# A change to a kernel

A Trainium2 kernel in raw Bass for eight cores. Each change is traced through the code before it is run; then its result is given, and at the end why.

## The inputs

From the reference program:

~~~python
D_MODEL = 1024
BATCH = 8
SEQ = 4096
DEPTH = 1
MEM_LEN = 256
MIX_WIDTH = D_MODEL
CONV_CH = MIX_WIDTH // 2
CONV_WIDTH = 31
CONV_PAD = CONV_WIDTH // 2
HEAD_DIM = 64
ATTN_CH = MIX_WIDTH - CONV_CH
N_Q_HEADS = ATTN_CH // HEAD_DIM
N_KV_HEADS = max(N_Q_HEADS // 4, 1)
KV_CH = N_KV_HEADS * HEAD_DIM
WINDOW = 128
BLOCK = 128
ROPE_THETA = 10000.0
MEM_HEADS = 4
MEM_HEAD_DIM = D_MODEL // MEM_HEADS
D_FF = -(-8 * D_MODEL // (3 * 256)) * 256
IN_COLS = 2 * CONV_CH + ATTN_CH + 2 * KV_CH
EPS = 1e-6
kernel_name = "hybrid_conformer_swa_encoder_block"
def setup_inputs(seed: int = 0) -> dict:
    key = jax.random.key(seed)
    ks = jax.random.split(key, 24)
    L = DEPTH
    def nrm(k, shape, scale):
        return jax.random.normal(k, shape, jnp.float32) * scale
    def gain(k, shape):
        return 1.0 + 0.05 * jax.random.normal(k, shape, jnp.float32)
    return {
        "x": nrm(ks[0], (BATCH, SEQ, D_MODEL), 1.0),
        "mem": nrm(ks[1], (BATCH, MEM_LEN, D_MODEL), 1.0),
        "g_mix": gain(ks[2], (L, D_MODEL)),
        "w_in": nrm(ks[3], (L, D_MODEL, IN_COLS), D_MODEL ** -0.5),
        "b_in": nrm(ks[4], (L, IN_COLS), 0.02),
        "w_dw": nrm(ks[5], (L, CONV_WIDTH, CONV_CH), CONV_WIDTH ** -0.5),
        "b_dw": nrm(ks[6], (L, CONV_CH), 0.02),
        "g_conv_ln": gain(ks[7], (L, CONV_CH)),
        "b_conv_ln": nrm(ks[8], (L, CONV_CH), 0.02),
        "attn_sink": nrm(ks[9], (L, N_Q_HEADS), 0.5),
        "w_out": nrm(ks[10], (L, MIX_WIDTH, D_MODEL), MIX_WIDTH ** -0.5),
        "b_out": nrm(ks[11], (L, D_MODEL), 0.02),
        "g_mem_q": gain(ks[12], (L, D_MODEL)),
        "g_mem_kv": gain(ks[13], (L, D_MODEL)),
        "w_mem_q": nrm(ks[14], (L, D_MODEL, D_MODEL), D_MODEL ** -0.5),
        "w_mem_kv": nrm(ks[15], (L, D_MODEL, 2 * D_MODEL), D_MODEL ** -0.5),
        "w_mem_o": nrm(ks[16], (L, D_MODEL, D_MODEL), D_MODEL ** -0.5),
        "g_ffn": gain(ks[17], (L, D_MODEL)),
        "w_gate": nrm(ks[18], (L, D_MODEL, D_FF), D_MODEL ** -0.5),
        "w_up": nrm(ks[19], (L, D_MODEL, D_FF), D_MODEL ** -0.5),
        "w_down": nrm(ks[20], (L, D_FF, D_MODEL), D_FF ** -0.5),
        "g_final": gain(ks[21], (D_MODEL,)),
    }
~~~

## The kernel

This version passes the check below. Parts that the changes do not touch are left out, as marked.

~~~python
import numpy as np
import concourse.bass as bass
import concourse.mybir as mybir
from concourse.bass_utils import run_bass_kernel_spmd
F32 = mybir.dt.float32
BF16 = mybir.dt.bfloat16
AF = mybir.ActivationFunctionType
ALU = mybir.AluOpType
P = 128
S = 4096
D = 1024
KC = 8
T = 512
NG = S // T
NB = S // P
# ... lines 16 to 19 left out
class Atom:
    __slots__ = ("w", "r")
    def __init__(self):
        self.w = ()
        self.r = []
class Buf:
    def __init__(self, atoms=None, excl=False):
        self.atoms = atoms if atoms is not None else [Atom()]
        self.excl = excl
def bufs(n):
    return [Buf() for _ in range(n)]
class DmaSem:
    def __init__(self, nc, name, group=False):
        self.sem = nc.alloc_semaphore(name)
        self.count = 0
        self.last = None
        self.group = group
class Op:
    __slots__ = ("e", "idx", "fn", "deps", "dma", "me", "waits", "signal", "cost", "nbytes", "n", "slack", "rank", "ready", "left", "succ", "start")
class Sched:
    ENG = ["pe", "act", "dve", "pool", "sp"]
    NEAR = {"pe": 0, "act": 1 << 30, "dve": 1 << 30, "pool": 1 << 30, "sp": 0}
    COST = {"pe": 1.0, "act": 0.6, "dve": 0.69, "pool": 0.6, "sp": 0.1}
    ISSUE = {"sp": 0.32, "act": 0.1, "pool": 0.6}
    LAT = {"pe": 0.3, "act": 0.12, "dve": 0.12, "pool": 0.15, "sp": 0.1}
    def __init__(self, nc):
        self.nc = nc
        self.eng = {"pe": nc.tensor, "act": nc.scalar, "dve": nc.vector, "pool": nc.gpsimd, "sp": nc.sync}
        self.ops = []
        self.bias = 0
        self.sems = {e: nc.alloc_semaphore("prog_" + e) for e in self.ENG}
    def op(self, e, fn, reads=(), writes=(), dma=None, cost=None, nbytes=0, after=(), touch=(), slack=0.0):
        xr = [b for b in reads if b.excl and b not in writes]
        if xr:
            writes = list(writes) + xr
            reads = [b for b in reads if not b.excl]
        deps = set(after)
        for b in reads:
            for a in b.atoms:
                deps.update(a.w)
        for b in writes:
            for a in b.atoms:
                deps.update(a.w)
                deps.update(a.r)
        o = Op()
        o.e = e
        o.fn = fn
        o.dma = dma
        o.cost = self.COST[e] if cost is None else cost
        o.nbytes = nbytes
        o.slack = slack
        o.rank = len(self.ops) + self.bias
        if dma is not None:
            o.cost = self.ISSUE[e]
            if dma.last is not None and not dma.group:
                deps.add(dma.last)
            dma.last = o
        o.deps = deps
        o.waits = []
        o.signal = False
        o.n = len(self.ops)
        self.ops.append(o)
        for b in list(reads) + list(touch):
            for a in b.atoms:
                a.r.append(o)
        for b in writes:
            for a in b.atoms:
                a.w = (o,)
                a.r = []
        return o
    def arrange(self):
        for o in self.ops:
# ... lines 92 to 94 left out
        for o in self.ops:
            for d in o.deps:
                d.succ.append(o)
        free = {e: 0.0 for e in self.ENG}
        queue = {"pool": 0.0, "hw": 0.0}
        wait = {e: [] for e in self.ENG}
        for o in self.ops:
            if o.left == 0:
                wait[o.e].append(o)
        for _ in range(len(self.ops)):
            t, e = min((max(free[e], min(o.ready for o in wait[e])), e) for e in self.ENG if wait[e])
            o = min((o for o in wait[e] if o.ready <= t), key=lambda z: z.rank)
# ... lines 107 to 111 left out
            else:
# ... lines 113 to 116 left out
                queue[q] = t0 + o.nbytes / rate
                end = queue[q] + 2.0
            for s in o.succ:
# ... lines 120 to 122 left out
                if s.left == 0:
                    s.ready += s.slack
                    wait[s.e].append(s)
        self.ops.sort(key=lambda z: (z.start, z.n))
    def finalize(self):
        self.arrange()
        count = {e: 0 for e in self.ENG}
        for o in self.ops:
# ... lines 131 to 138 left out
        targets = set()
        for o in self.ops:
# ... lines 141 to 145 left out
        for o in self.ops:
            if o.dma is None:
                opmap[(o.e, o.idx)] = o
        for o in self.ops:
            kn = known[o.e]
            need = {}
            for dep in sorted(o.deps, key=lambda z: z.n):
# ... lines 153 to 168 left out
            for k, v in need.items():
                o.waits.append((k, v))
                if kn.get(k, -1) < v:
                    kn[k] = v
                if isinstance(k, str):
                    opmap[(k, v)].signal = True
                    sn = snap.get((k, v))
                    if sn is not None:
                        for kk, vv in sn.items():
                            if kn.get(kk, -1) < vv:
                                kn[kk] = vv
# ... lines 180 to 186 left out
        for o in self.ops:
# ... lines 188 to 191 left out
        for o in self.ops:
            eng = self.eng[o.e]
            for k, v in o.waits:
                if isinstance(k, str):
                    eng.wait_ge(self.sems[k], rank[(k, v)])
                else:
                    eng.wait_ge(k.sem, v)
                nw += 1
            ins = o.fn()
            if o.dma is not None:
                ins.then_inc(o.dma.sem, 16)
            elif o.signal:
                ins.then_inc(self.sems[o.e], 1)
        self.stats = dict(n_ops=len(self.ops), n_waits=nw, signals=cnt, end=max(o.start for o in self.ops))
    def final_wait(self, e, dsems):
        eng = self.eng[e]
        for ds in dsems:
            if ds.count > 0:
                eng.wait_ge(ds.sem, ds.count)
NW = 42
WS = 98
NPAD = 15 + S + 35
ARENA_KB = 199
# ... lines 215 to 220 left out
def build_program():
    nc = bass.Bass("TRN2", target_bir_lowering=False)
    sc = Sched(nc)
    def dram_in(name, shape, dt=F32):
        return nc.dram_tensor(name, list(shape), dt, kind="ExternalInput").ap()
    def dram_tmp(name, shape, dt):
        return nc.dram_tensor(name, list(shape), dt, kind="Internal").ap()
    x_d = dram_in("x", [S, D])
    mem_d = dram_in("mem", [MEM, D])
    w_in_d = dram_in("w_in", [P, KC, 1792])
    b_in_d = dram_in("b_in", [1792])
    w_dw_d = dram_in("w_dw", [31, 512])
    b_dw_d = dram_in("b_dw", [512])
    vec_d = dram_in("vecs", [P, 40])
    sink_d = dram_in("attn_sink", [8])
    b_out_d = dram_in("b_out", [D])
    g_fin_d = dram_in("g_final", [D])
    w_out_d = dram_in("w_out", [P, KC * D])
    wmem_d = dram_in("w_memory", [8, P, 4096])
    gu_d = dram_in("w_gate_up", [11, P, 4096])
    wd_d = dram_in("w_down", [2, P, NFC * 512])
    rope_d = dram_in("rope", [NG, P, 4, 2, 64])
    ident_d = dram_in("c_ident", [P, P])
# ... lines 244 to 250 stand in the diff
    s_v = dram_tmp("s_v", [NPAD, 512], BF16)
# ... lines 252 to 258 stand in the diff
    ones_pad = sb("ones_pad", [P, P], BF16)
    bout_pad = sb("bout_pad", [P, D], BF16)
    mask = sb("mask", [P, 384], BF16)
    gfin = sb("gfin", [P, D], F32)
    vecs = sb("vecs_sb", [P, 40], F32)
    vech = sb("vech", [P, 8], F32)
    sink = sb("sink_sb", [P, 8], F32)
    nsink = sb("nsink", [P, 8], F32)
    mhalf = sb("mhalf", [P, 4], F32)
    NSTAT = 8
    stats = [sb("stat%d" % i, [P, 4], F32) for i in range(NSTAT)]
# ... lines 270 to 274 left out
    cb = Buf()
    cb2 = Buf()
    arena = sb("arena", [P, ARENA_KB * 512], BF16)
    atoms = [Atom() for _ in range(ARENA_KB * 2)]
# ... lines 279 to 286 left out
    def reg(off, nkb, dt, *shape):
        return view(off, nkb, dt, shape), Buf(atoms[int(off * 2):int((off + nkb) * 2)])
    def fresh(off, nkb):
        a = Atom()
        for b_ in atoms[int(off * 2):int((off + nkb) * 2)]:
            a.r.extend(b_.w)
            a.r.extend(b_.r)
        a.r = sorted(set(a.r), key=lambda z: z.n)
        return Buf([a])
    NBANK = 8
    banks = [nc.alloc_psum_tensor("bank%d" % i, [P, 512], F32) for i in range(NBANK)]
    bank_b = [Buf(excl=True) for _ in range(NBANK)]
    rot = {}
    flags = {}
    def take(key, lo, n):
        i = rot.get(key, 0)
        rot[key] = i + 1
        k = lo + i % n
# ... lines 305 to 314 left out
    def give_f(bk, bkb):
        free_f.append((bk, bkb))
    def give_p(g, bk, bkb):
        if g or ("late" in flags and not any(bkb is bank_b[i] for i in range(4))):
            free_p.append((bk, bkb))
        else:
            free_a.append((bk, bkb))
    def late_banks():
        flags["late"] = 1
        held = list(free_a)
        free_a.clear()
# ... lines 326 to 338 stand in the diff
        def f():
            ins = None
            n = len(pairs)
            for k, (l, r) in enumerate(pairs):
                ins = nc.tensor.matmul(out_ap, l, r, start=(k == 0), stop=(k == n - 1))
            return ins
        return f
    def tr_group(items):
        def f():
            ins = None
            for o, i_ in items:
# ... lines 350 to 355 left out
    def give_stat(st, stb):
        free_stat.append((st, stb))
# ... lines 358 to 368 left out
    csem = DmaSem(nc, "consts", True)
    csem2 = DmaSem(nc, "consts2", True)
    wst, wst_b = reg(167.5, 2, F32, 512)
    wh, wh_b = reg(165, 1, BF16, 512)
    band, band_b = reg(166, 0.5, BF16, 256)
    bpad, bpad_b = reg(159, 3.5, BF16, 1792)
    zt, zt_b = reg(166.5, 1, BF16, 512)
    w_in = [reg(67 + 3.5 * k, 3.5, BF16, 1792) for k in range(KC)]
    T8 = [reg(42 + 12.5 * k, 12.5, BF16, 64, WS) for k in range(2)]
    NX = 5
    xt = [reg(o_, 4, F32, D) for o_ in (95, 99, 103, 107, 111)]
    xt_sem = [DmaSem(nc, "xt%d" % k) for k in range(NX)]
    ropet = [reg(125 + 2 * k, 2, F32, 4, 2, 64) for k in range(2)]
    rope_sem = [DmaSem(nc, "rope%d" % k) for k in range(2)]
    ORDER = list(range(6)) + [NB, NB + 1] + list(range(6, NB))
    POS = {n: k for k, n in enumerate(ORDER)}
    def load_x(k):
        if k >= len(ORDER):
            return
        n = ORDER[k]
        ap, b_ = xt[k % NX]
        src = x_d[n * P:(n + 1) * P, :] if n < NB else mem_d[(n - NB) * P:(n - NB + 1) * P, :]
        dma("sp", ap, src, [], [b_], xt_sem[k % NX], [wop])
    def load_rope(g):
        ap, b_ = ropet[g % 2]
        dma("sp", ap, rope_d[g], [], [b_], rope_sem[g % 2])
    sc.op("dve", lambda: nc.vector.memset(wst, 0.0), writes=[wst_b])
    wsem = DmaSem(nc, "wdw")
    wop = dma("sp", wst[0:31, :], w_dw_d, [], [wst_b], wsem)
    bsem = DmaSem(nc, "band")
    dma("pool", band, band_d, [], [band_b], bsem)
    i1 = dma("pool", ident[:], ident_d, [], [], csem2)
# ... lines 401 to 410 stand in the diff
    sc.op("dve", lambda: nc.vector.memset(ones_pad[:], 0.0), writes=[cb2])
    sc.op("dve", lambda: nc.vector.memset(ones_pad[0:1, :], 1.0), writes=[cb2])
    sc.op("dve", lambda: nc.vector.memset(bout_pad[:], 0.0), writes=[cb2])
    sc.op("dve", lambda: nc.vector.memset(bpad, 0.0), writes=[bpad_b])
    sc.op("dve", lambda: nc.vector.memset(zt, 0.0), writes=[zt_b])
    i2 = dma("pool", mask[:], mask_d, [], [], csem2)
    bisem = DmaSem(nc, "bi")
    dma("pool", bpad[0:1, :], b_in_d.unsqueeze(0), [], [bpad_b], bisem)
    bosem = DmaSem(nc, "bo")
    dma("pool", bout_pad[0:1, :], b_out_d.unsqueeze(0), [], [cb2], bosem)
    id_b = Buf()
    id_b.atoms[0].w = (i1, i2)
    cb.atoms[0].w = (c1, c2)
    sc.op("dve", lambda: nc.vector.tensor_scalar(vech[:], vecs[:, 32:40], 0.5, None, ALU.mult), reads=[cb], writes=[cb2])
    sc.op("dve", lambda: nc.vector.tensor_scalar(nsink[:], sink[:], -1.0, None, ALU.mult), reads=[cb], writes=[cb2])
    v_tile = bufs(NB)
    v_pad = Buf()
    zsem = DmaSem(nc, "zpad", True)
    z1 = dma("sp", s_v[0:15, :], zt[0:15, :], [zt_b], [], zsem)
    z2 = dma("sp", s_v[15 + S:NPAD, :], zt[0:35, :], [zt_b], [], zsem)
    v_pad.atoms[0].w = (z1, z2)
    bdw = gfin
    gfin_b = Buf()
    bdsem = DmaSem(nc, "bdw")
    dma("sp", bdw[:, 0:512], b_dw_d.partition_broadcast(P), [], [gfin_b], bdsem)
    def build_t(e, get):
        ta, tb_ = T8[e % 2]
        done = []
        for k in range(13):
            n = min(8, WS - 8 * k)
# ... lines 441 to 447 left out
            sc.op("pe", f, reads=[band_b, wh_b], writes=[bkb], cost=0.05 + 0.04 * n)
            src = bk[:, 0:64 * n].rearrange("p (t c) -> p c t", c=64)
            dst = ta[:, :, 8 * k:8 * k + n]
            part = Buf()
            part.atoms[0].r = sorted(set(x_ for a in tb_.atoms for x_ in a.r), key=lambda z: z.n)
            if (k % 2 if e < 2 else k % 3 == 2):
                o = sc.op("dve", lambda src=src, dst=dst: nc.vector.tensor_copy(dst, src), reads=[bkb], writes=[part])
            else:
                o = sc.op("act", lambda src=src, dst=dst: nc.scalar.copy(dst, src), reads=[bkb], writes=[part])
            done.append(o)
# ... lines 458 to 465 stand in the diff
    rtA, rtA_b = reg(129, 2.5, F32, 640)
    rtB, rtB_b = reg(131.5, 2.5, F32, 640)
    qrot = [reg(134 + k, 1, BF16, 512) for k in range(2)]
    krot = [reg(136 + 0.5 * k, 0.5, BF16, P) for k in range(2)]
    tht = [reg(137 + 2 * k, 2, F32, 512) for k in range(2)]
    v2t = [reg(141 + k, 1, BF16, 512) for k in range(3)]
    v2_sem = [DmaSem(nc, "v2s%d" % k) for k in range(3)]
    qst = [reg(144 + 4 * k, 4, BF16, 4, T) for k in range(2)]
    kst = [reg(152 + 2 * k, 2, BF16, 2, T) for k in range(2)]
    vst = [reg(156 + 1.5 * k, 1.5, BF16, 4, 192) for k in range(2)]
    st_sem = [[DmaSem(nc, "st%d_%d" % (a_, k)) for k in range(2)] for a_ in range(3)]
    q_g = bufs(NG)
    k_g = bufs(NG)
    vv_g = bufs(NG)
    for k in range(2):
        sc.op("dve", lambda k=k: nc.vector.memset(kst[k][0], 0.0), writes=[kst[k][1]])
        sc.op("dve", lambda k=k: nc.vector.memset(vst[k][0], 0.0), writes=[vst[k][1]])
    casts = []
    scr_b = {}
# ... lines 485 to 492 stand in the diff
        cast(("gu", m), s_gu[m], gu_d[m])
    WDC = [(0, 8), (8, 16), (16, 22)]
    for u in range(2):
        for m, (c0, c1) in enumerate(WDC):
            cast(("wd", u, m), s_wd[u][:, c0 * 512:c1 * 512], wd_d[u][:, c0 * 512:c1 * 512])
    cast_n = [0]
    def next_cast(after):
        k = cast_n[0]
        if k >= len(casts):
# ... lines 502 to 508 stand in the diff
        if k >= len(ORDER):
            return
        st, stb = next_stat()
        xa, xb = xt[k % NX]
        na, nb_ = xnb[k % NXN]
        sq(xa, xb, na, nb_, st, stb)
        rstd(st, stb)
        scaled(na, nb_, xa, xb, st, stb)
        give_stat(st, stb)
    def a_trans(n, ha, hb, gc):
# ... lines 519 to 525 left out
    a_last = [None]
    def a_proj(n, c0, w):
        ha, hb = hT[n % 2]
        bk, bkb = bank_all()
        pairs = [(ones_pad[:], bpad[:, c0:c0 + w])] + [(ha[:, kc, :], w_in[kc][0][:, c0:c0 + w]) for kc in range(KC)]
        o = sc.op("pe", mm_group(bk[:, 0:w], pairs), reads=[cb2, bpad_b, hb] + [w_[1] for w_ in w_in], writes=[bkb], cost=pe_cost(9, w))
        a_last[0] = o
# ... lines 533 to 557 left out
    def a_qk(n):
# ... lines 559 to 567 left out
        sc.op("act", lambda: nc.scalar.copy(qst[g % 2][0][:, :, ts_], pq[:, 0:4, :]), reads=[bkb], writes=[qst[g % 2][1]])
        sc.op("act", lambda: nc.scalar.copy(kst[g % 2][0][0:64, 0, ts_], pq[0:64, 4, :]), reads=[bkb], writes=[kst[g % 2][1]], cost=0.27)
        sc.op("act", lambda: nc.scalar.copy(kst[g % 2][0][64:P, 1, ts_], pq[64:P, 4, :]), reads=[bkb], writes=[kst[g % 2][1]], cost=0.27)
        if t == 3:
            s_ = g % 2
            dma("sp", s_q[g], qst[s_][0].rearrange("p a n -> p (a n)"), [qst[s_][1]], [q_g[g]], st_sem[0][s_])
            dma("sp", s_k[:, :, g * T:(g + 1) * T], kst[s_][0], [kst[s_][1]], [k_g[g]], st_sem[1][s_])
            dma("sp", s_vv[:, 4 * g:4 * g + 4, :], vst[s_][0], [vst[s_][1]], [vv_g[g]], st_sem[2][s_])
    def a_glu(n):
        ba, bab = a_proj(n, 768, 512)
        bg, bgb = a_proj(n, 1280, 512)
        th, thb = tht[n % 2]
        vv, vvb = v2t[n % 3]
# ... lines 581 to 588 stand in the diff
    vws = [reg(7 * k, 7, BF16, 7, 512) for k in range(6)]
    vw_sem = [DmaSem(nc, "vw%d" % k) for k in range(6)]
    vw_last = [min(NB - 1, (WS * (7 * k + 6) + P - 16) // P) for k in range(6)]
    def load_vw(k):
        r0 = 7 * k * WS
# ... lines 594 to 600 stand in the diff
    mring_sem = [DmaSem(nc, "mring%d" % k) for k in range(5)]
    mslot = (0, 1, 2, 3, 4, 2, 3, 4)
    KmT = view(169, 4, BF16, (KC, MEM))
# ... lines 604 to 613 stand in the diff
        ua, ub = mring[mslot[k // 4]]
        w3 = fit(ua, (KC, 512))
        j = oc % 4
        bk, bkb = bank()
        sc.op("pe", mm_group(bk[:, 0:MEM], [(w3[:, kc, j * P:(j + 1) * P], memT[:, kc, :]) for kc in range(KC)]),
              reads=[ub] + memT_b, writes=[bkb], cost=pe_cost(8, MEM))
# ... lines 620 to 626 stand in the diff
        else:
            m = n - NB
            a_trans(n, memT[:, :, m * P:(m + 1) * P], memT_b[m], 16)
    for k in range(3):
        a_norm(k)
    trans(0)
    for k, n in enumerate(ORDER):
        if k + 1 < len(ORDER):
            trans(ORDER[k + 1])
        if n >= NB:
            a_norm(k + 3)
            load_x(k + NX)
# ... lines 639 to 641 left out
        bq, bqb = a_proj(n, 0, 512)
        bkv, bkvb = a_proj(n, 512, 256)
        a_rope(n, bq, bqb, bkv, bkvb)
        if n > 0:
            a_qk(n - 1)
        a_norm(k + 3)
        load_x(k + NX)
        a_glu(n)
        if 12 <= n < 28 and n % 2 == 0:
            mem_kv((n - 12) // 2, bank_all)
        for j in range(6):
# ... lines 653 to 668 stand in the diff
        ta, tb_ = T8[e % 2]
        for c0 in range(0, 64, 12):
            n = min(12, 64 - c0)
            bk, bkb = take("cv", 0, 2)
            def f(e=e, c0=c0, n=n, bk=bk, ta=ta):
                ins = None
                for k in range(n):
                    ins = nc.tensor.matmul(bk[0:WS, NW * k:NW * (k + 1)], ta[:, c0 + k, :], vw_ap[:, :, 64 * e + c0 + k],
                                           start=True, stop=True)
                return ins
            o = sc.op("pe", f, reads=[tb_] + [v_[1] for v_ in vws], writes=[bkb], cost=0.1 * n)
            src = bk[0:WS, 0:NW * n].rearrange("p (c b) -> p b c", c=n)
            cc = 64 * (e % 2) + c0
            dst = ya[0:WS, :, cc:cc + n]
            bb = bdw[0:WS, 64 * e + c0:64 * e + c0 + n].unsqueeze(1).to_broadcast([WS, NW, n])
# ... lines 684 to 695 stand in the diff
        return view(off, nkb, dt, shape), fresh(off, nkb)
    NSLOT = 4
    ring = [mk(8 * k, 8, BF16, 4096) for k in range(NSLOT)]
    ring_sem = [DmaSem(nc, "ring%d" % k) for k in range(NSLOT)]
    WK, _ = mk(137, 16, BF16, KC, D)
    WK_b = [fresh(137 + 2 * k, 2) for k in range(KC)]
    VW = view(153, 16, BF16, (KC, D))
    VW_b = [reg(153 + 2 * k, 2, BF16, D)[1] for k in range(KC)]
    def note(*key):
        flags[key] = flags.get(key, 0) + 1
    WO, WO_b = mk(40, 16, BF16, KC, D)
    wosem = DmaSem(nc, "wo")
    wo_op = dma("sp", WO.rearrange("p a n -> p (a n)"), s_out, [scr_b[("out", 0)], scr_b[("out", 1)]], [WO_b], wosem, [y0])
# ... lines 709 to 712 left out
    def ring_load(j, after=()):
        if j >= len(units):
            return
        key = units[j]
        assert scr_b[key].atoms[0].w
        ap, b_ = ring[j % NSLOT]
        if key[0] == "gu":
            src = s_gu[key[1]]
            n = 4096
        else:
            c0, c1 = WDC[key[2]]
            src = s_wd[key[1]][:, c0 * 512:c1 * 512]
            n = (c1 - c0) * 512
        dma("sp", ap[:, 0:n], src, [scr_b[key]], [b_], ring_sem[j % NSLOT], after)
# ... lines 727 to 734 left out
    def mem_steps():
        L = []
        def wk(u, dk):
            def f():
# ... lines 739 to 757 left out
                if dk == 7 and u == 0:
                    mload(7)
# ... lines 760 to 762 left out
        def vw_(u, hl, mt, uu):
            def f():
# ... lines 765 to 771 left out
                if uu:
                    sc.op("act", lambda: nc.scalar.copy(dst, bk[:]), reads=[bkb], writes=[VW_b[k]])
# ... lines 774 to 778 left out
        for u in range(2):
            for dk in range(8):
                L.append((28 + 4.5 * u + 0.55 * dk, wk(u, dk)))
        n = 0
        for u in range(2):
            for hl in range(2):
                for mt in range(2):
                    for uu in range(2):
                        L.append((37.5 + 0.6 * n, vw_(u, hl, mt, uu)))
                        n += 1
        return L
    for u in range(2, 5):
        mload(u)
# ... lines 792 to 798 left out
    m0_atoms = [actT_b[6 + c].atoms[0] for c in range(12)]
    xres = [[mk((105, 56)[s_] + 4 * t, 4, F32, D) for t in range(4)] for s_ in range(2)]
    xres_sem = [[DmaSem(nc, "xr%d_%d" % (s_, t)) for t in range(4)] for s_ in range(2)]
    out_sem = [[DmaSem(nc, "os%d_%d" % (s_, t)) for t in range(4)] for s_ in range(2)]
# ... lines 803 to 808 left out
    qT_sem = DmaSem(nc, "qT")
    Pt = view(181, 6, BF16, (8, 384))
    PTt = [view(187 + 2 * k, 2, BF16, (8, P)) for k in range(3)]
    p_atoms = [fresh(181 + 0.5 * k, 0.5).atoms[0] for k in range(24)]
    Pt_b = Buf(p_atoms[0:12])
    PTt_b = [Buf(p_atoms[12 + 4 * k:16 + 4 * k]) for k in range(3)]
    hTm0 = [(view(121 + 2 * k, 2, BF16, (KC, P)), Buf(m0_atoms[2 * k:2 * k + 2])) for k in range(2)]
    Pm0 = [(view(125 + 2 * k, 2, BF16, (4, MEM)), Buf(m0_atoms[4 + 2 * k:6 + 2 * k])) for k in range(2)]
    PmT0 = [(view(129 + 2 * k, 2, BF16, (KC, P)), Buf(m0_atoms[8 + 2 * k:10 + 2 * k])) for k in range(2)]
    hTm = [(view(181 + 2 * k, 2, BF16, (KC, P)), Buf(p_atoms[4 * k:4 * k + 4])) for k in range(2)]
    Pm = [(view(185 + 2 * k, 2, BF16, (4, MEM)), Buf(p_atoms[8 + 4 * k:12 + 4 * k])) for k in range(2)]
    PmT = [(view(189 + 2 * k, 2, BF16, (KC, P)), Buf(p_atoms[16 + 4 * k:20 + 4 * k])) for k in range(2)]
    kz, kz_b = mk(193, 3, BF16, 2, 768)
    kz_sem = DmaSem(nc, "kz")
    vz, vz_b = mk(196, 2.5, BF16, 6, 192)
# ... lines 824 to 830 stand in the diff
    asm_b = [bufs(5) for _ in range(NSM)]
    msm = [sb("msm%d" % k, [P, 12], F32) for k in range(2)]
    msm_b = [bufs(3) for _ in range(2)]
    free_xn = list(xn2)
    free_asm = [(asm[k], asm_b[k]) for k in range(NSM)]
    def prefetch(g):
        lo = 4 * g - 1
        b0 = max(lo, 0)
        b1 = min(lo + 6, NB)
        def f():
            dma("sp", qT.rearrange("p a n -> p (a n)"), s_q[g], [q_g[g]], [qT_b], qT_sem, (), 0.0 if g else 30.0)
            gs = sorted(set(b_ // 4 for b_ in range(b0, b1)))
            dma("sp", kz[:, :, (b0 - lo) * P:(b1 - lo) * P], s_k[:, :, b0 * P:b1 * P], [k_g[k] for k in gs], [kz_b], kz_sem, (), 0.0 if g else 30.0)
            dma("sp", vz[:, b0 - lo:b1 - lo, :], s_vv[:, b0:b1, :], [vv_g[k] for k in gs], [vz_b], vz_sem, (), 0.0 if g else 30.0)
            for t in range(2 if g else 4):
                y_load(g, t)
            note("pre", g)
        return f
    yl_last = [None]
    def pace(g):
        if g == 0:
            next_cast([sc.ops[-1]])
# ... lines 853 to 860 stand in the diff
        return lambda: flags.get(key, 0) >= 1
    def xn_free():
        return len(free_xn) >= 1
    def p_chains(g, last_f=None, off=0.0, bias=0):
        chains = []
        bias_now = [bias]
        xs = xres[g % 2]
        cur = [None]
        def start():
            cur[0] = []
            chains.append(cur[0])
        def add(tau, fn, *guards):
# ... lines 873 to 877 left out
            cur[0].append((tau + off, ranked, guards))
        def xload(t):
            def f():
                b = 4 * g + t
                dma("sp", xs[t][0], x_d[b * P:(b + 1) * P, :], [], [xs[t][1]], xres_sem[g % 2][t], yl0 if g < 2 else (), 0.0)
                note("x", g, t)
            return f
        def ln_stat(t):
            def f():
                ya, yb = ybuf(g, t)
# ... lines 888 to 894 stand in the diff
            return f
        def ln_z(t):
            def f():
                ya, yb = ybuf(g, t)
                bs, bb = bnst[t % 2], bnst_b[t % 2]
                za, zb = zt4[t]
                sc.op("dve", lambda: nc.vector.tensor_scalar(za, ya, bs[:, 6:7], bs[:, 9:10], ALU.subtract, ALU.mult),
                      reads=[yb, bb], writes=[zb], cost=0.55)
                if t + 2 < 4 and g > 0:
                    y_load(g, t + 2)
# ... lines 905 to 917 left out
        def ln_silu(cc):
            def f():
                pst, bkb = lnb[cc // 2]
                src = pst[:, cc % 2, :]
                (ta, tb), (wa, wb) = sil[cc % 2]
                sc.op("act", lambda: nc.scalar.activation(ta, src, AF.Tanh, bias=vech[:, 4 + cc:5 + cc], scale=vech[:, cc:cc + 1]),
                      reads=[bkb, cb2], writes=[tb], cost=0.78)
                sc.op("dve", lambda: nc.vector.tensor_scalar(wa, src, vech[:, cc:cc + 1], vech[:, 4 + cc:5 + cc], ALU.mult, ALU.add),
                      reads=[bkb, cb2], writes=[wb], cost=0.81)
                sc.op("dve", lambda: nc.vector.scalar_tensor_tensor(ymixT[:, cc, :], ta, 1.0, wa, ALU.add, ALU.mult),
                      reads=[tb, wb], writes=[ymc_b[cc]])
# ... lines 929 to 933 left out
        def attention(t, t0):
# ... lines 935 to 941 left out
            def scores(pp):
                def f():
                    bl = []
                    for h2 in range(2):
# ... lines 946 to 955 left out
                        bl.append((bk, bkb))
                    st[("bk", pp)] = bl
                return f
            def smax(pp):
                def f():
                    a = st["s"]
                    b_ = st["b"]
                    for h2 in range(2):
                        bk, bkb = st[("bk", pp)][h2]
                        sc.op("dve", lambda bk=bk, h2=h2: nc.vector.tensor_reduce(
                            a[:, 0, 2 * pp + h2:2 * pp + h2 + 1], bk[:, w0:w1], mybir.AxisListType.X, ALU.max),
                            reads=[bkb], writes=[b_[0]], cost=0.56)
                    c = slice(2 * pp, 2 * pp + 2)
                    sc.op("dve", lambda: nc.vector.scalar_tensor_tensor(a[:, 1, c], a[:, 0, c], -0.125, nsink[:, c], ALU.mult, ALU.min),
                          reads=[b_[0], cb2], writes=[b_[1]], cost=0.17)
                return f
            def exps(pp):
                def f():
                    a = st["s"]
                    b_ = st["b"]
                    flags["Pt"] = 1
                    for h2 in range(2):
                        hh = 2 * pp + h2
                        bk, bkb = st[("bk", pp)][h2]
                        sc.op("act", lambda bk=bk, hh=hh: nc.scalar.activation(
                            Pt[:, hh, w0:w1], bk[:, w0:w1], AF.Exp, bias=a[:, 1, hh:hh + 1], scale=0.125, accum_out=a[:, 2, hh:hh + 1]),
                            reads=[bkb, b_[1]], writes=[Pt_b, b_[2]], cost=0.78)
                        give_p(g, bk, bkb)
                return f
            def den1():
                a = st["s"]
                b_ = st["b"]
                sc.op("dve", lambda: nc.vector.tensor_tensor(a[:, 3, :], a[:, 1, :], sink[:], ALU.add),
                      reads=[b_[1], cb], writes=[b_[3]], cost=0.17)
                sc.op("act", lambda: nc.scalar.activation(a[:, 3, :], a[:, 3, :], AF.Exp), reads=[b_[3]], writes=[b_[3]], cost=0.2)
            def den2():
                a = st["s"]
                b_ = st["b"]
                sc.op("dve", lambda: nc.vector.tensor_tensor(a[:, 4, :], a[:, 3, :], a[:, 2, :], ALU.add),
                      reads=[b_[2], b_[3]], writes=[b_[4]], cost=0.17)
                sc.op("dve", lambda: nc.vector.reciprocal(a[:, 4, :], a[:, 4, :]), reads=[b_[4]], writes=[b_[4]], cost=0.21)
                for hh in range(8):
                    sc.op("dve", lambda hh=hh: nc.vector.tensor_scalar(Pt[:, hh, w0:w1], Pt[:, hh, w0:w1], a[:, 4, hh:hh + 1], None, ALU.mult),
                          reads=[b_[4]], writes=[Pt_b], cost=0.33)
                free_asm.append((a, b_))
            def ptr(k):
                def f():
# ... lines 1003 to 1006 left out
                    sc.op("act", lambda: nc.scalar.copy(PTt[k], pst), reads=[bkb], writes=[PTt_b[k]], cost=1.02)
# ... lines 1008 to 1012 left out
            def pv():
                bk, bkb = bank_p(g)
                pairs = []
                for k in kbs:
                    for h2 in range(2):
                        pairs.append((vz[:, t + k, 64 * h2:64 * h2 + P], PTt[k][:, 4 * h2:4 * h2 + 4, :]))
# ... lines 1019 to 1035 left out
            for pp in range(4):
                sp_ = 1.6 if g else 1.9
                seq.append((t0 + sp_ * pp, scores(pp), (banks_free(g, 2),)))
                seq.append((t0 + sp_ * pp + 1.0, smax(pp), ()))
                seq.append((t0 + sp_ * pp + 1.8, exps(pp), (pt_free,) if pp == 0 else ()))
            for tau, fn, gd in sorted(seq, key=lambda z: z[0]):
# ... lines 1042 to 1048 left out
        def proj(t, weights, wbufs, lhs, lhsb, bias):
            out = []
            for u in range(2):
                bk, bkb = bank_p(g)
                pairs = [(lhs(k), weights[:, k, u * 512:(u + 1) * 512]) for k in range(KC)]
                rd = list(lhsb) + list(wbufs)
                if bias:
                    pairs = [(ones_pad[:], bout_pad[:, u * 512:(u + 1) * 512])] + pairs
                    rd = rd + [cb2]
                sc.op("pe", mm_group(bk[:], pairs), reads=rd, writes=[bkb], cost=pe_cost(len(pairs), 512))
                out.append((bk, bkb))
# ... lines 1060 to 1067 left out
        def out_proj(t, t0):
            st = {}
            def a():
                pace(g)
# ... lines 1072 to 1076 left out
        def norm_chain(t, t0, use, *guards):
# ... lines 1078 to 1087 left out
            def n4():
# ... lines 1089 to 1093 left out
                free_xn.append(st["x"])
# ... lines 1095 to 1102 left out
            add(t0 + 3.4, n4, banks_free(g, 1), *guards[1:2])
            add(t0 + 4.0, n5, *guards[1:2])
        def mem_chain(t, t0):
            st = {}
            ha, hb = (hTm if g else hTm0)[t % 2]
            pa, pb = (Pm if g else Pm0)[t % 2]
            pta, ptb = (PmT if g else PmT0)[t % 2]
            ms = msm[t % 2]
            msb = msm_b[t % 2]
            def ev_m(p):
                pst, bkb = p
# ... lines 1114 to 1120 stand in the diff
                    bk, bkb = st["s"][u]
                    sc.op("dve", lambda u=u, bk=bk: nc.vector.tensor_reduce(
                        ms[:, 2 * u:2 * u + 2], bk[:].rearrange("p (h m) -> p h m", h=2), mybir.AxisListType.X, ALU.max),
                        reads=[bkb], writes=[msb[0]])
                sc.op("dve", lambda: nc.vector.tensor_scalar(ms[:, 0:4], ms[:, 0:4], -1.0 / 16, None, ALU.mult), reads=[msb[0]], writes=[msb[0]], cost=0.17)
            def s_exp():
                for h in range(4):
                    bk, bkb = st["s"][h // 2]
                    sc.op("act", lambda h=h, bk=bk: nc.scalar.activation(
                        pa[:, h, :], bk[:, (h % 2) * MEM:(h % 2 + 1) * MEM], AF.Exp, bias=ms[:, h:h + 1], scale=1.0 / 16, accum_out=ms[:, 4 + h:5 + h]),
                        reads=[bkb, msb[0]], writes=[pb, msb[1]], cost=0.67)
# ... lines 1132 to 1138 left out
            def p_tr():
# ... lines 1140 to 1143 left out
                sc.op("act", lambda: nc.scalar.copy(pta, pst), reads=[bkb], writes=[ptb], cost=1.02)
# ... lines 1145 to 1169 left out
        cur[0].sort(key=lambda z: z[0])
# ... lines 1171 to 1187 left out
    def final_steps(g):
        L = []
        xs = xres[g % 2]
        for t in range(4):
# ... lines 1192 to 1197 left out
            def f3(t=t, st=st):
                s_, sb2 = st["s"]
                sc.op("dve", lambda: nc.vector.scalar_tensor_tensor(xs[t][0], xs[t][0], s_[:, 2:3], gfin[:], ALU.mult, ALU.mult),
                      reads=[sb2, gfin_b], writes=[xs[t][1]], cost=1.3)
# ... lines 1202 to 1206 left out
            L.append((0.3 + 1.2 * t, f1))
            L.append((1.2 + 1.2 * t, f2))
            L.append((2.4 + 1.2 * t, f3))
            L.append((5.0 + 1.2 * t, f4))
        return L
    def f_steps(g):
        L = []
        xs = xres[g % 2]
        def unit(c):
# ... lines 1216 to 1250 left out
            L.append((3.5 * c, gate))
            L.append((3.5 * c + 1.75, up))
            L.append((3.5 * c + 1.8, th))
            L.append((3.5 * c + 2.9, w))
            L.append((3.5 * c + 3.7, a))
        for c in range(NFC):
            unit(c)
        for u in range(2):
            st = {}
            def chunk(u, c, st):
                def f():
                    if c == 0:
                        st["b"] = [bank_f() for _ in range(4)]
                    m = [k for k, (c0, c1) in enumerate(WDC) if c0 <= c < c1][0]
                    c0, c1 = WDC[m]
                    ua, ub = ring_use()
                    w3 = fit(ua[:, 0:(c1 - c0) * 512], (c1 - c0, 512))
                    for t in range(4):
                        bk, bkb = st["b"][t]
                        sc.op("pe", lambda t=t, bk=bk: nc.tensor.matmul(bk[:], actT[c][:, t * P:(t + 1) * P], w3[:, c - c0, :],
                                                                      start=(c == 0), stop=(c == NFC - 1)),
                              reads=[actT_b[c], ub], writes=[bkb], cost=0.223)
                    if c == c1 - 1:
# ... lines 1274 to 1282 left out
            for c in range(NFC):
                L.append((77.6 + 19.8 * u + 0.87 * c, chunk(u, c, st)))
            for t in range(4):
                L.append((77.6 + 19.2 + 19.8 * u + 0.1 + 0.1 * t, ev(u, st, t)))
        return L
    def run(fixed, chains):
        fixed = sorted(fixed, key=lambda z: z[0])
        heads = [[0, 0.0, fixed and [(z[0], z[1], z[2:]) for z in fixed]]] + [[0, 0.0, c] for c in chains]
        heads = [h for h in heads if h[2]]
        while heads:
            h = min(heads, key=lambda z: z[2][z[0]][0] + z[1])
# ... lines 1294 to 1305 left out
    yl0 = [yl_last[0]]
    def pre(g, tau=98.0):
        return [(tau, prefetch(g), (lambda: flags.get(("att", g - 1), 0) >= 4, seen("ln", g - 1)))]
    for j in range(NSLOT):
        ring_load(j, [wo_op, yl_last[0]])
# ... lines 1311 to 1315 left out
    for g in range(1, NG):
# ... lines 1317 to 1322 left out
        if g + 2 < NG:
            ch.append(pre(g + 2))
# ... lines 1325 to 1345 left out
def _layout(f):
# ... lines 1347 to 1349 left out
    w_in = f("w_in").reshape(D, 1792)[:, cols].reshape(KC, P, 1792).transpose(1, 0, 2)
# ... lines 1351 to 1357 left out
    for w in (wkv[:, :D], wkv[:, D:]):
        for u in range(2):
            units.append(w[:, 512 * u:512 * u + 512].reshape(KC, P, 512).transpose(1, 0, 2).reshape(P, 4096))
    for u in range(2):
        units.append(wq[:, 512 * u:512 * u + 512].T.reshape(4, P, D).transpose(1, 0, 2).reshape(P, 4096))
    for u in range(2):
        units.append(wo[512 * u:512 * u + 512].reshape(4, P, D).transpose(1, 0, 2).reshape(P, 4096))
# ... lines 1365 to 1370 left out
    d = dict(w_in=w_in, b_in=f("b_in").reshape(1792)[cols], w_dw=f("w_dw").reshape(31, 512), b_dw=f("b_dw").reshape(512),
# ... lines 1372 to 1375 left out
def kernel(**inputs):
    if "prog" not in _CACHE:
        _CACHE["prog"] = build_program()
    nc, sc = _CACHE["prog"]
# ... lines 1380 to 1383 left out
    mem = f("mem")
    in_maps = []
    for c in range(8):
        m = dict(shared)
        m["x"] = np.ascontiguousarray(x[c])
        m["mem"] = np.ascontiguousarray(mem[c])
        in_maps.append(m)
    res = run_bass_kernel_spmd(nc, in_maps, core_ids=list(range(8)))
    out = np.stack([np.asarray(res.results[c]["out"], dtype=np.float32) for c in range(8)], axis=0)
    return out
~~~

## The check

Each version is built for the chip and then run in the instruction-level simulator with its race detector on. The run must end, and the outputs must be finite and agree with the reference within bounds. A version can fail by a data race, a semaphore race, a deadlock, NaN or inf, wrong values, a read of memory that it has not written, or a refusal by the build. The simulator fills memory that was never written with NaN and refuses most reads of bytes that still belong to an earlier tile. The race detector takes semaphore waits and drains, with what follows from them, as order. Queue order serves between TensorE's matmuls and transposes, except in the row-tile case below; on another engine it does not order a compute instruction's write after an earlier compute instruction's read, whatever the distance. It also counts as data races, when nothing orders them, two engines on one PSUM bank and 32-partition quadrant, reads included; two matmuls from different row tiles of one tiling mode into one bank and quadrant; and two Pool instructions in which different Q7 cores both read or both write the same 16 partitions, the cores being counted from each operand's start partition. A wait on an engine's compute instruction covers its earlier compute instructions. Most reads of SBUF or PSUM bytes last written under another tensor's name are refused, padding included.

## Change 1, to the kernel above

~~~diff
--- before.py
+++ after.py
@@ -244,7 +244,6 @@
     mask_d = dram_in("c_mask", [P, 384])
     band_d = dram_in("c_band", [P, 256])
     out_d = nc.dram_tensor("out", [S, D], F32, kind="ExternalOutput").ap()
-    s_mem = dram_tmp("s_mem", [8, P, 4096], BF16)
     s_out = dram_tmp("s_out", [P, KC * D], BF16)
     s_gu = dram_tmp("s_gu", [11, P, 4096], BF16)
     s_wd = dram_tmp("s_wd", [2, P, NFC * 512], BF16)
@@ -252,7 +251,7 @@
     s_q = dram_tmp("s_q", [NG, P, 4 * T], BF16)
     s_k = dram_tmp("s_k", [P, 2, S], BF16)
     s_vv = dram_tmp("s_vv", [P, NB, 192], BF16)
-    s_y = dram_tmp("s_y", [NW * WS, 512], F32)
+    s_y = dram_tmp("s_y", [4, WS, NW, P], F32)
     def sb(name, shape, dt):
         return nc.alloc_sbuf_tensor(name, list(shape), dt)
     ident = sb("ident", [P, P], BF16)
@@ -326,13 +325,13 @@
         for bk, bkb in held:
             give_p(0, bk, bkb)
         free_a.extend((banks[i], bank_b[i]) for i in range(4))
-    def dma(e, out, in_, reads, writes, sem, after=(), slack=0.0):
+    def dma(e, out, in_, reads, writes, sem, after=(), slack=0.0, k=1.0):
         eng = {"sp": nc.sync, "act": nc.scalar, "pool": nc.gpsimd}[e]
         n = 1
         for s_ in in_.shape:
             n *= s_
         n *= 2 if in_.dtype == BF16 else 4
-        return sc.op(e, lambda: eng.dma_start(out=out, in_=in_), reads=reads, writes=writes, dma=sem, nbytes=n, after=after, slack=slack)
+        return sc.op(e, lambda: eng.dma_start(out=out, in_=in_), reads=reads, writes=writes, dma=sem, nbytes=n * k, after=after, slack=slack)
     def pe_cost(k, n):
         return 0.05 + k * (0.006 + n * 0.000435)
     def mm_group(out_ap, pairs):
@@ -401,10 +400,31 @@
     c1 = dma("sp", vecs[:], vec_d, [], [], csem)
     c2 = dma("sp", sink[:], sink_d.partition_broadcast(P), [], [], csem)
     win_sem = [DmaSem(nc, "win%d" % k) for k in range(KC)]
-    for k in range(KC):
-        dma("pool", w_in[k][0], w_in_d[:, k, :], [], [w_in[k][1]], win_sem[k])
+    wstage = [reg(7 * k if k < 6 else 170 + 7 * (k - 6), 7, F32, 1792) for k in range(KC)]
+    def load_win(k):
+        dma("sp", wstage[k][0], w_in_d[:, k, :], [], [wstage[k][1]], win_sem[k], [wop])
+    def conv_win(k):
+        sa, sb2 = wstage[k]
+        wa, wb = w_in[k]
+        for c0, c1, e in ((0, 640, "dve"), (640, 1216, "act"), (1216, 1792, "pool")):
+            part = Buf([Atom()])
+            part.atoms[0].r = list(wb.atoms[0].r)
+            if e == "dve":
+                o = sc.op("dve", lambda c0=c0, c1=c1: nc.vector.tensor_copy(wa[:, c0:c1], sa[:, c0:c1]), reads=[sb2], writes=[part], cost=0.55)
+            elif e == "act":
+                o = sc.op("act", lambda c0=c0, c1=c1: nc.scalar.copy(wa[:, c0:c1], sa[:, c0:c1]), reads=[sb2], writes=[part], cost=0.7)
+            else:
+                o = sc.op("pool", lambda c0=c0, c1=c1: nc.gpsimd.tensor_copy(wa[:, c0:c1], sa[:, c0:c1]), reads=[sb2], writes=[part], cost=1.3)
+            for a in wb.atoms:
+                a.w = a.w + (o,)
     load_rope(0)
-    for n in range(NX):
+    load_x(0)
+    for k in range(4):
+        load_win(k)
+    load_x(1)
+    for k in range(4, KC):
+        load_win(k)
+    for n in range(2, NX):
         load_x(n)
     sc.op("dve", lambda: nc.vector.tensor_scalar(wh, wst, 0.5, None, ALU.mult), reads=[wst_b], writes=[wh_b])
     sc.op("dve", lambda: nc.vector.memset(mhalf[:], -0.5), writes=[cb2])
@@ -458,8 +478,14 @@
         for a in tb_.atoms:
             a.w = tuple(done)
             a.r = []
+    for k in range(4):
+        conv_win(k)
     build_t(0, bank_all)
+    for k in range(4, 6):
+        conv_win(k)
     build_t(1, bank_all)
+    for k in range(6, KC):
+        conv_win(k)
     NXN = 3
     xnb = [reg(o_, 2, BF16, D) for o_ in (115, 117, 119)]
     hT = [reg(121 + 2 * k, 2, BF16, KC, P) for k in range(2)]
@@ -485,8 +511,6 @@
     def cast(key, dst, src):
         casts.append((key, dst, src))
         scr_b[key] = Buf()
-    for u in range(8):
-        cast(("mem", u), s_mem[u], wmem_d[u])
     for u in range(2):
         cast(("out", u), s_out[:, u * 4096:(u + 1) * 4096], w_out_d[:, u * 4096:(u + 1) * 4096])
     for m in range(11):
@@ -502,7 +526,7 @@
             return
         cast_n[0] += 1
         key, dst, src = casts[k]
-        rd = [scr_b[casts[k - 3][0]]] if 3 <= k < 16 else []
+        rd = [scr_b[casts[k - 3][0]]] if 3 <= k < 13 else []
         dma("pool", dst, src, rd, [scr_b[key]], DmaSem(nc, "cast%d" % k), after)
     xstat = {}
     def a_norm(k):
@@ -581,8 +605,8 @@
         sc.op("act", lambda: nc.scalar.activation(th, bg[:], AF.Tanh, scale=0.5), reads=[bgb], writes=[thb])
         sc.op("dve", lambda: nc.vector.scalar_tensor_tensor(vv, th, 1.0, ba[:], ALU.add, ALU.mult),
               reads=[thb, bab], writes=[vvb])
-        dma("sp", s_v[15 + n * P:15 + (n + 1) * P, :], vv, [vvb], [v_tile[n]], v2_sem[n % 3])
-    CAST_AT = (0, 2, 4, 6, 8, 10, 13, 15, 18, 20, 23, 25, 28)
+        dma("sp", s_v[15 + n * P:15 + (n + 1) * P, :], vv, [vvb], [v_tile[n]], v2_sem[n % 3], (), 0.0, 1.5)
+    CAST_AT = (1, 4, 7, 9, 11, 13, 15, 17, 19, 21, 23, 25, 27, 29, 31)
     def trans(n):
         a_trans(n, hT[n % 2][0], hT[n % 2][1], 0)
     vw_ap, _ = reg(0, 42, BF16, NW, 512)
@@ -594,7 +618,7 @@
         s0 = s_v[r0:r0 + 1, 0:512]
         full = bass.AP(s0.tensor, s0.offset, [[512, P], [WS * 512, 7], [1, 512]])
         lo = max(0, r0 - 15) // P
-        dma("sp", vws[k][0], full, [v_tile[n] for n in range(lo, vw_last[k] + 1)] + [v_pad], [vws[k][1]], vw_sem[k], (), 14.0 if k < 5 else 3.0)
+        dma("sp", vws[k][0], full, [v_tile[n] for n in range(lo, vw_last[k] + 1)] + [v_pad], [vws[k][1]], vw_sem[k], (), 14.0 if k < 5 else 3.0, 1.5)
     memT, memT_b = reg(173, 4, BF16, KC, MEM)
     memT_b = [memT_b, memT_b]
     mring = [reg(o_, 8, BF16, 4096) for o_ in (181, 189, 113, 121, 129)]
@@ -604,10 +628,10 @@
     KmT_b = [reg(169 + 0.5 * k, 0.5, BF16, MEM)[1] for k in range(KC)]
     VmT = view(109, 4, BF16, (KC, MEM))
     VmT_b = [reg(109 + 0.5 * k, 0.5, BF16, MEM)[1] for k in range(KC)]
-    def mload(u):
+    def mload(u, after=()):
         k = mslot[u]
         ap, b_ = mring[k]
-        dma("sp", ap, s_mem[u], [scr_b[("mem", u)]], [b_], mring_sem[k], (), 8.0)
+        dma("pool", ap, wmem_d[u], [], [b_], mring_sem[k], after)
     def mem_kv(k, bank):
         dst, dstb = ((KmT, KmT_b), (VmT, VmT_b))[k // 8]
         oc = k % 8
@@ -620,7 +644,7 @@
         sc.op("act", lambda: nc.scalar.copy(dst[:, oc, :], bk[:, 0:MEM]), reads=[bkb], writes=[dstb[oc]], cost=0.4)
         if k in (11, 15):
             mload(k // 4 + 3)
-    CAST_AT = (0, 2, 4, 6, 8, 10, 13, 15, 18, 20, 23, 25, 28)
+    CAST_AT = (1, 4, 7, 9, 11, 13, 15, 17, 19, 21, 23, 25, 27, 29, 31)
     def trans(n):
         if n < NB:
             a_trans(n, hT[n % 2][0], hT[n % 2][1], 0)
@@ -653,16 +677,17 @@
             if vw_last[j] == n:
                 load_vw(j)
         if n in CAST_AT:
-            next_cast([a_last[0]])
-            if cast_n[0] in (1, 2):
-                mload(cast_n[0] - 1)
+            k = CAST_AT.index(n)
+            if k < 2:
+                mload(k, [a_last[0]])
+            else:
+                next_cast([a_last[0]])
     a_qk(NB - 1)
     yq = [reg(67 + 21 * k, 21, F32, NW, P) for k in range(2)]
     yq_sem = [DmaSem(nc, "yq%d" % k) for k in range(2)]
     y_b0 = bufs(4)
     y_b1 = bufs(4)
     yq_sem2 = [DmaSem(nc, "yr%d" % k) for k in range(2)]
-    y_view = s_y.rearrange("(b p) c -> p b c", p=WS)
     for e in range(8):
         q = e // 2
         ya, yb = yq[q % 2]
@@ -684,12 +709,10 @@
             sc.op("dve", lambda src=src, dst=dst, bb=bb: nc.vector.tensor_tensor(dst, src, bb, ALU.add),
                   reads=[bkb, gfin_b], writes=[yb], cost=0.1 + 0.05 * n)
         if e % 2:
-            y0 = dma("sp", y_view[:, 0:6, q * P:(q + 1) * P], ya[0:WS, 0:6], [yb], [y_b0[q]], yq_sem[q % 2])
-            y1 = dma("sp", y_view[:, 6:NW, q * P:(q + 1) * P], ya[0:WS, 6:NW], [yb], [y_b1[q]], yq_sem2[q % 2], [y0], 8.0 if q == 3 else 0.0)
+            y0 = dma("sp", s_y[q][:, 0:6, :], ya[0:WS, 0:6], [yb], [y_b0[q]], yq_sem[q % 2])
+            y1 = dma("sp", s_y[q][:, 6:NW, :], ya[0:WS, 6:NW], [yb], [y_b1[q]], yq_sem2[q % 2], [y0], 8.0 if q == 3 else 0.0)
         if e + 2 < 8:
             build_t(e + 2, lambda: take("tb", 2, 2))
-        if e in (2, 4, 6):
-            next_cast([o])
     gfsem = DmaSem(nc, "gfin")
     dma("sp", gfin[:], g_fin_d.partition_broadcast(P), [], [gfin_b], gfsem)
     def mk(off, nkb, dt, *shape):
@@ -824,7 +847,7 @@
     vz_sem = DmaSem(nc, "vz")
     zt4 = [mk(36 + t, 1, BF16, 512) for t in range(4)]
     yt = [mk(32 + 2 * k, 2, F32, 512) for k in range(2)]
-    yt_sem = [DmaSem(nc, "yt%d" % k) for k in range(4)]
+    yt_sem = [DmaSem(nc, "yt%d" % k, True) for k in range(4)]
     sil = [(yt[0], yt[1]), (mk(84, 2, F32, 512), mk(86, 2, F32, 512))]
     thf = [mk(80 + 2 * k, 2, F32, 512) for k in range(2)]
     xn2 = [mk(88 + 2 * k, 2, BF16, D) for k in range(2)]
@@ -853,8 +876,22 @@
     def ybuf(g, t):
         return sil[1][t - 2] if g == 0 and t > 1 else yt[t % 2]
     def y_load(g, t):
-        b = 4 * g + t
-        yl_last[0] = dma("sp", ybuf(g, t)[0], s_y[b * P:(b + 1) * P, :], y_b0 + (y_b1 if g else []), [ybuf(g, t)[1]], yt_sem[t % 2 + (2 if g == 0 and t > 1 else 0)])
+        ya, yb = ybuf(g, t)
+        y4 = ya.rearrange("p (q c) -> p q c", q=4)
+        sem = yt_sem[t % 2 + (2 if g == 0 and t > 1 else 0)]
+        lo = (4 * g + t) * P
+        hi = lo + P
+        ops = []
+        r = lo
+        while r < hi:
+            w_, p0 = r // WS, r % WS
+            n = min(WS - p0, hi - r)
+            ops.append(dma("sp", y4[r - lo:r - lo + n], s_y[:, p0:p0 + n, w_, :].rearrange("q p c -> p q c"),
+                           y_b0 + (y_b1 if g else []), [yb] if not ops else [], sem, (), 0.0, 2.0))
+            r += n
+        for a in yb.atoms:
+            a.w = tuple(ops)
+        yl_last[0] = ops[-1]
     def banks_free(g, n):
         return lambda: len(free_p if g else free_a) >= n
     def seen(*key):
@@ -888,7 +925,6 @@
                 bs, bb = bnst[t % 2], bnst_b[t % 2]
                 sc.op("dve", lambda: nc.vector.bn_stats(bs[:, 0:6], ya), reads=[yb], writes=[bb], cost=0.69)
                 sc.op("dve", lambda: nc.vector.bn_aggr(bs[:, 6:8], bs[:, 0:6]), reads=[bb], writes=[bb], cost=0.19)
-                pace(g)
                 sc.op("dve", lambda: nc.vector.tensor_scalar(bs[:, 8:9], bs[:, 7:8], EPS, None, ALU.add), reads=[bb], writes=[bb], cost=0.16)
                 sc.op("pool", lambda: nc.gpsimd.tensor_tensor(bs[:, 9:10], bs[:, 8:9], mhalf[:, 0:1], ALU.pow),
                       reads=[bb, cb2], writes=[bb])
@@ -1114,7 +1150,8 @@
                 sc.op("act", lambda: nc.scalar.copy(ha, pst), reads=[bkb], writes=[hb], cost=1.02)
             norm_chain(t, t0 - 4, ev_m, lambda: (g == 0 or flags.get(("att", g), 0) >= 4) and (t < 2 or flags.get(("mc", g, t - 2), 0) >= 1))
             def s_mm():
-                pace(g)
+                if t < 2:
+                    pace(g)
                 st["s"] = proj(t, WK, WK_b, lambda k: ha[:, k, :], [hb], False)
             def s_max():
                 for u in range(2):
~~~

### Trace

1. The hunks, in the diff's order.
- `s_mem` is dropped, and `s_y` becomes `[4, WS, NW, P]`.
- `dma` gains `k`, which scales only `nbytes`, a cost input.
- `w_in` is loaded as F32 on SP into `wstage` and converted in three column pieces on DVE, ACT and Pool. The x loads are now interleaved with the `load_win` calls.
- `conv_win` calls are placed around `build_t(0)` and `build_t(1)`.
- The eight "mem" casts go. The throttle bound changes from 16 to 13.
- The `s_v` store and `load_vw` pass k=1.5. `CAST_AT` gets 15 entries.
- `mload` becomes a casting Pool DMA from `wmem_d`, taking `after`.
- The loop over `ORDER` sends two `mload`s and then casts. The y stores use `s_y[q]`, and the casts at e = 2, 4, 6 go.
- `yt_sem` becomes group semaphores, and `y_load` is split into pieces.
- `pace` leaves `ln_stat` and is limited to t < 2 in `s_mm`.

2. `wstage`: k=0..5 cover KB 0 to 42, and k=6, 7 cover 170 to 177 and 177 to 184. `wst` is at 167.5 to 169.5, `T8` at 42 to 67, `w_in` at 67 to 95, `xt` at 95 to 115, and `bpad`, `wh`, `band`, `zt` at 159 to 167.5. There is no overlap. Later tenants (`vws` at 0 to 42, `memT` at 173, `mring` at 181) are `reg` views over the same half-KB atoms, and the conversions register as readers in those atoms, so their writers wait. This closes.

3. `conv_win`: the pieces 0:640, 640:1216 and 1216:1792 are disjoint and cover 1792 columns. Each has its own `part`, and `a.w = a.w + (o,)` puts all three in every atom, so `a_proj`, reading `w_[1]`, waits for all. The first conversion reads `sb2`, written by `load_win`. A Pool copy from SBUF to SBUF is legal, and core by core each reads and writes its own partitions. This closes.

4. `mload`: F32 in DRAM to BF16 in SBUF is a cast. The Trainium skill's page on DMA ties a cast to GpSimd issue, and `"pool"` is what is used. Slots: `mslot = (0,1,2,3,4,2,3,4)`, with `writes=[b_]` on each load, so reuse waits for the readers. `mload(0)` and `mload(1)` fall at n=1 and n=4, before `mem_kv` at n=12. This closes.

5. Cast count: 2 "out" + 11 "gu" + 6 "wd" = 19. `CAST_AT` gives 15 − 2 = 13. For g=0, `out_proj` paces 4 times and `s_mm` twice, making 6, and 13 + 6 = 19. The two "out" casts come at n=7 and n=9, before `wo_op`. The assertion in `ring_load` sees at least eleven gu keys filled before the first loads. The count agrees.

6. Layout of `s_y`: the store `s_y[q][:, 0:6, :]` has shape [98, 6, 128], matching `ya[0:WS, 0:6]`. For token row r, the address is `[q, r % 98, r // 98, :]`. Load (g=0, t=0): lo=0, hi=128. Piece A has w_=0, p0=0, n=98. Piece B has r=98, w_=1, p0=0, n=30. Load (g=1, t=0): lo=512, so w_=5, p0=22, n=76, then a piece of n=52 into rows 76 to 127. Last load (g=7, t=3): lo=3968, w_=40, p0=48, n=50, then w_=41, p0=0, n=78. All are in bounds. For g=0 the rows reach 511, window 5, so `y_b0` (windows 0 to 5) suffices. Indices are right.

7. Dependencies of the pieces. Is the second piece held behind the previous users of the buffer? The line is `y_b0 + (y_b1 if g else []), [yb] if not ops else [], sem, (), 0.0, 2.0`. For piece A, `writes=[yb]`, so `op` adds `a.w` and `a.r` of `yb`. For piece B, `writes=[]` and `after=()`, so its deps are only the writers of `y_b0` and `y_b1`. One more source remains: `if dma.last is not None and not dma.group`. `yt_sem` is now built with `True`, so that edge is skipped too. Piece B therefore has no edge to any reader or writer of `yt[0]`.

8. Could SP queue order stand in? If B were always issued after A, A's waits on SP would come first and order B. `arrange`, however, puts an op in `wait[e]` when its `left` reaches 0 and picks `min((o for o in wait[e] if o.ready <= t), key=lambda z: z.rank)`. B has `left == 0` once the y stores are modelled done, while A for g=1 stays out until the readers of group 0's `yt[0]` are placed. SP is mostly idle, with an issue cost of 0.32, so B of (1,0), and the B pieces of later groups, become eligible soon after `y1` of q=3 and go to the first idle SP time. The final sort by `z.start` emits them in that order, ahead of their own A. Lines 107 to 122 are partly left out, but the printed pick shows no rule tying B to A.

9. Consequence by hand. B of (0,0) writes rows 98 to 127 of `yt[0]`, and B of (1,0) writes rows 76 to 127 of the same 2 KB per partition. The second waits only for y stores. The DVE `bn_stats` and `ln_z` reads of `ya`, and the ACT tanh write of `sil[0]` into `yt[0]`, are also unordered against it. B of (2,0), lo=1024, w_=10, p0=44, n=54, has rows 54 to 127 and meets B of (1,0) on rows 76 to 127. The Trainium skill's DMA page says two DMAs through one engine are not ordered, so two such pieces also race with each other. A data race follows on every such schedule.

10. Even within g=0: `ybuf(0, 2)` is `sil[1][0]` at KB 84 to 86, inside `yq[0]` at 67 to 88. `y1` of q=2 reads that range. Piece A waits through `fresh`. Piece B of (0,2) waits only for `y_b0`, not for `y1`. This is a second pair without an edge.

11. Semaphore: `yt_sem[0]` now counts pieces from different loads that may be in flight together, so a wait for an early value could be met by a foreign +16. The Trainium skill warns of two in-flight DMAs sharing one semaphore. What value a group dep takes is in lines 131 to 168, left out. If it were the total, readers could hang instead.

12. Weighing: the loose second piece touches memory others are using as soon as it is issued. The semaphore ambiguity (C), a hang (D) or stale values (F) come from the same lines but hang on unseen code or later reads. The overwrite of the `yt` bytes follows from printed lines alone, so a data race is forecast.

Verdict before the run: it fails with a data race (chance of passing: 5 in 100).

### Result

The version failed with a data race.

~~~text
RaceCondition: Single-core race (core 0)
WRITE(arena) without proper synchronization with prior op WRITE(arena) that updates yt0 to 48, but this WRITE only waited on yt0 >= 32. Both are SDMA packets (numbered per (queue, engine) ring, over the whole run, in the order their producers registered them): prior is packets on HWDGE queue of SP (qSPDynamicHW) engines 0,1,2,3,4,5,6,7,8,9,10,11,12 (#151 on engine 0); current is packets on HWDGE queue of SP (qSPDynamicHW) engines 0,1,2,3,4,5,6,7,8,9,10,11,12,13 (#153 on engine 0): the two DMAs spray these bytes over their engines differently (or the simulator does not know which engine moves w [cut]
Prior Instruction I-6196 :  SP DMACopy out=[dt.float32@arena_set+3879936:[[50944, 52], [128, 4], [1, 128]]] in=[dt.float32@s_y_set+768:[[5376, 52], [526848, 4], [1, 128]]] queue=qSPDynamicHW mode=Copy oob_is_err=True cce_op=AluOpType.bypass single_packet=False ant_dge_precooked=True  update:S[yt0]+=16
Current Instruction I-6209 :  SP DMACopy out=[dt.float32@arena_set+823296:[[50944, 98], [128, 4], [1, 128]]] in=[dt.float32@s_y_set+1024:[[5376, 98], [526848, 4], [1, 128]]] queue=qSPDynamicHW mode=Copy oob_is_err=True cce_op=AluOpType.bypass single_packet=False ant_dge_precooked=True  update:S[yt0]+=16
~~~

## Trying a fix

Steps 7 and 8 found it: the prior is the second piece of load (1,0), partition 76, window 6; the current is the second of (1,2), partition 16, window 8. Removing `True` from `yt_sem` restores the `dma.last` edge, and chains each later piece behind its first piece's waits.

~~~diff
--- before.py
+++ after.py
@@ -848,5 +848,5 @@
     zt4 = [mk(36 + t, 1, BF16, 512) for t in range(4)]
     yt = [mk(32 + 2 * k, 2, F32, 512) for k in range(2)]
-    yt_sem = [DmaSem(nc, "yt%d" % k, True) for k in range(4)]
+    yt_sem = [DmaSem(nc, "yt%d" % k) for k in range(4)]
     sil = [(yt[0], yt[1]), (mk(84, 2, F32, 512), mk(86, 2, F32, 512))]
     thf = [mk(80 + 2 * k, 2, F32, 512) for k in range(2)]
~~~

Every piece now waits for the previous one on its semaphore, so the second and third pieces follow the first, which waits for the buffer's earlier users. Increments no longer overlap, and `a.w` still holds all pieces for the readers. No semaphore or space is added. The risk is a fault that this race hid, in the converted weights, the direct memory weight loads or the casts; their printed dependencies look closed. Chance of passing: 86 in 100.

The patched version passed the check.

The run confirms the cause as far as the check goes (the patched version was not run on a chip). The patch cures the fault and leaves the `s_y` layout and the split loads in place. It adds order between pieces of one load that write disjoint rows, so their overlap is given up. The printed code shows no second place with this slip. The `w_in`, `mload` and cast hunks passed in company and are not proven alone.

## Why change 1 failed

The rule: every piece of a load into a reused buffer needs an order after the earlier writers and readers of the bytes that it writes. It comes from the code and the message.

Before the change each load was one DMA with `writes=[yb]`, which brought those edges, and its semaphore was not a group, so `dma.last` also held it behind the earlier load.

A chip can be harmed too: with no wait on the first one's completion between them, nothing orders the writes of two DMAs on one queue, and the pieces can also overwrite rows still unread (not run on a chip).

The trace in hindsight. Step 7 decided it, by finding that later pieces get neither the `yb` edges nor the `dma.last` edge. Step 8 gave the early issue, which the 48 confirms although lines of `arrange` are left out. Step 9 named the piece of (1,0), but paired it with (2,0), where the message has the middle piece of (1,2), a three-piece load the trace never ran.

Step 10's pair with `y1` is not in the message. In the patched version the later piece follows its first piece, which waits for the readers gathered by `fresh`. Step 11 rested partly on left-out lines. In the patched version the pieces on one semaphore follow one another, so no two of them are in flight together.

To carry over. When one DMA into a reused buffer is split into pieces, check that every piece, not just the first, is ordered after the earlier writers and readers of its bytes, above all if the semaphore's chaining is switched off and a scheduler may reorder issue.
